# A change to a kernel

A Trainium2 kernel in Tile for eight cores. Each change is traced through the code before it is run; then its result is given, and at the end why.

## The inputs

From the reference program:

~~~python
D_MODEL = 2048
BATCH = 1
SEQ = 256
DEPTH = 2
CHUNK = 64
Q_BLOCK = 128
SB_HEADS = 8
SB_HEAD_DIM = 128
SB_WIDTH = SB_HEADS * SB_HEAD_DIM
MLA_HEADS = 8
MLA_NOPE = 128
MLA_ROPE = 64
MLA_V = 128
MLA_Q_LORA = 768
MLA_KV_LORA = 512
ROPE_THETA = 10000.0
D_FF = 5632
CONV_WIDTH = 3
EPS = 1e-6
IN_SPLITS = [SB_WIDTH, SB_WIDTH, SB_WIDTH, MLA_Q_LORA, MLA_KV_LORA, MLA_ROPE, D_MODEL, D_MODEL]
IN_COLS = int(sum(IN_SPLITS))
kernel_name = "hybrid_stickbreak_mla_convffn"
_drawn_inputs = setup_float32
def setup_float32(seed: int = 0) -> dict:
    key = jax.random.key(0)
    ks = jax.random.split(key, 20)
    f32 = jnp.float32
    def w(k, shape, fan_in):
        return jax.random.normal(k, shape, f32) * (fan_in ** -0.5)
    def gain(k, shape):
        return 1.0 + 0.02 * jax.random.normal(k, shape, f32)
    return {
        "x": jax.random.normal(ks[0], (BATCH, SEQ, D_MODEL), f32),
        "norm1_g": gain(ks[1], (DEPTH, D_MODEL)),
        "w_in": w(ks[2], (DEPTH, D_MODEL, IN_COLS), D_MODEL),
        "b_gate": 0.02 * jax.random.normal(ks[3], (DEPTH, 2 * D_MODEL), f32),
        "q_norm_g": gain(ks[4], (DEPTH, MLA_Q_LORA)),
        "w_uq": w(ks[5], (DEPTH, MLA_Q_LORA, MLA_HEADS * (MLA_NOPE + MLA_ROPE)), MLA_Q_LORA),
        "kv_norm_g": gain(ks[6], (DEPTH, MLA_KV_LORA)),
        "w_ukv": w(ks[7], (DEPTH, MLA_KV_LORA, MLA_HEADS * (MLA_NOPE + MLA_V)), MLA_KV_LORA),
        "w_proj_sb": w(ks[8], (DEPTH, SB_WIDTH, D_MODEL), SB_WIDTH),
        "w_proj_mla": w(ks[9], (DEPTH, MLA_HEADS * MLA_V, D_MODEL), MLA_HEADS * MLA_V),
        "w_out": w(ks[10], (DEPTH, D_MODEL, D_MODEL), D_MODEL),
        "norm2_g": gain(ks[11], (DEPTH, D_MODEL)),
        "w_up": w(ks[12], (DEPTH, D_MODEL, 2 * D_FF), D_MODEL),
        "conv_w": w(ks[13], (DEPTH, CONV_WIDTH, 2 * D_FF), CONV_WIDTH),
        "conv_b": 0.02 * jax.random.normal(ks[14], (DEPTH, 2 * D_FF), f32),
        "w_down": w(ks[15], (DEPTH, D_FF, D_MODEL), D_FF),
        "final_g": gain(ks[16], (D_MODEL,)),
    }
def setup_float32(seed=0):
    import zlib
    import numpy as np
    out = dict(_drawn_inputs(seed))
    spreads = {}
    factors = {'norm1_g': 4.087,
     'b_gate': 8.0,
     'q_norm_g': 8.0,
     'kv_norm_g': 8.0,
     'norm2_g': 2.808,
     'conv_b': 2.821,
     'final_g': 2.899}
    for name, (base, spread) in spreads.items():
        noise = np.random.default_rng([zlib.crc32(name.encode()), seed]).standard_normal(out[name].shape)
        drawn = base * np.exp(spread * noise) if base else spread * noise
        out[name] = __import__('jax').numpy.asarray(drawn.astype(out[name].dtype))
    for name, factor in factors.items():
        out[name] = (out[name] * factor).astype(out[name].dtype)
    return out
def setup_inputs():
    return {k: jnp.asarray(v).astype(jnp.bfloat16) for k, v in setup_float32(0).items()}
~~~

## The kernel

This version passes the check below. Parts that the changes do not touch are left out, as marked.

~~~python
import numpy as np
import concourse.bass as bass
from concourse import mybir
BF = mybir.dt.bfloat16
F16 = mybir.dt.float16
F32 = mybir.dt.float32
U16 = mybir.dt.uint16
ACTF = mybir.ActivationFunctionType
ALU = mybir.AluOpType
AX = mybir.AxisListType
D = 2048
SEQ = 256
T = 128
NT = 16
FF = 704
# ... lines 16 to 43 left out
def kernel(tc, ins, outs):
    nc = tc.nc
    out = outs[0]
    V, A, PE = nc.vector, nc.scalar, nc.tensor
    pid = nc.sync.partition_id()
    A.preload_act_table_set("natural_log_exp_and_others")
    x_in = ins["x"]
    table = nc.inline_tensor(rope_table(), "ropetab")
    import contextlib
    es = contextlib.ExitStack()
    with es:
        cst = es.enter_context(tc.sbuf_pool(name="cst", bufs=1))
        wp = es.enter_context(tc.sbuf_pool(name="wp", bufs=1))
        ex = es.enter_context(tc.sbuf_pool(name="ex", bufs=1))
# ... lines 58 to 84 stand in the diff
        nc.scalar.dma_start(out=grow[:], in_=ins["norm1_g"][0].rearrange("(r c) -> r c", c=128))
        prow = cst.tile([128, 128], BF, name="prow")
        V.memset(prow[:], 0.0)
        rope = cst.tile([64, 512], F32, name="rope")
        def load_params():
            G = nc.gpsimd
            p2 = G.partition_id()
            ld = lambda d, s: G.dma_start(out=d, in_=s)
            ld(prow[30:32, 0:96], ins["q_norm_g"][:, :])
            ld(prow[32:34, 64:128], ins["kv_norm_g"][:, :])
            ld(rope[:], table[:, :])
            ld(xown[:], x_in[0].rearrange("(h p) c -> p h c", p=128)[:, :, bass.ds(p2 * 256, 256)])
            ld(prow[16:18, :], ins["norm1_g"][1, bass.ds(p2 * 256, 256)].rearrange("(r c) -> r c", c=128))
            ld(prow[18:22, :], ins["norm2_g"].rearrange("l (r c) -> (l r) c", c=128))
            ld(prow[22:26, :], ins["b_gate"][:, bass.ds(p2 * 256, 256)].rearrange("l (r c) -> l r c", c=128))
            ld(prow[26:30, :], ins["b_gate"][:, bass.ds(p2 * 256 + D, 256)].rearrange("l (r c) -> l r c", c=128))
# ... lines 101 to 107 stand in the diff
                   ins["conv_b"][:, bass.ds(main, 640)].rearrange("l (r c) -> l r c", c=128))
                ld(prow[116:122, which * 64:which * 64 + 64],
                   ins["conv_w"][:, :, bass.ds(rest, 64)].rearrange("l t c -> (l t) c"))
                ld(prow[122:124, which * 64:which * 64 + 64], ins["conv_b"][:, bass.ds(rest, 64)])
        W = {}
        def load_win_c(l):
            w = ins["w_in"][l].rearrange("(t p) c -> p t c", p=128)
            m1 = w4([128, NT, 96], f"m1_{l}")
            load(m1[:], w[:, :, bass.ds(pid * 96 + OFF[3], 96)])
            m2 = w4([128, NT, 128], f"m2_{l}")
            load(m2[:, :, 64:128], w[:, :, bass.ds(pid * 64 + OFF[4], 64)])
            load(m2[:, :, 0:64], w[:, :, OFF[5]:OFF[5] + 64])
            W["m1", l], W["m2", l] = m1, m2
        def load_win_qkv(l):
            w = ins["w_in"][l].rearrange("(t p) c -> p t c", p=128)
# ... lines 123 to 126 left out
        def load_u(l):
# ... lines 128 to 135 left out
            W["ukv", l] = t
        def load_gates(l):
            w = ins["w_in"][l].rearrange("(t p) c -> p t c", p=128)
            for g in range(2):
                for kh in range(2):
                    t = w4([128, 8, 256], f"g{g}{kh}_{l}")
                    load(t[:], w[:, kh * 8:kh * 8 + 8, bass.ds(pid * 256 + OFF[6 + g], 256)])
                    W["g", g, kh, l] = t
        def load_mid(l):
            for n in ("w_proj_sb", "w_proj_mla"):
                t = w4([128, 8, 256], f"{n}_{l}")
                load(t[:], ins[n][l].rearrange("(t p) c -> p t c", p=128))
                W[n, l] = t
            for kh in range(2):
                t = w4([128, 8, 256], f"wo{kh}_{l}")
# ... lines 151 to 160 stand in the diff
                t = w4([128, D], f"dn{k}_{l}") if k > 0 else dn0
                if k > 0:
                    load(t[:], ins["w_down"][l, k * 128 - 64:k * 128 + 64, :])
                else:
                    load(t[64:128], ins["w_down"][l, 0:64, :])
                W["dn", k, l] = t
        G = nc.gpsimd
        identt = cst.tile([128, 128], F32, name="identf")
        G.memset(identt[:], 0.0)
# ... lines 170 to 175 stand in the diff
        load_win_qkv(0)
        load_gates(0)
        load_mid(0)
        load_up(0)
        identf = identt[:]
        identb = cst.tile([128, 128], BF, name="identb")
        V.tensor_copy(identb[:], identf)
        ident16 = cst.tile([128, 128], F16, name="ident16")
        V.tensor_copy(ident16[:], identf)
        negtri = cst.tile([128, 128], F16, name="negtri")
        G.memset(negtri[:], -1.0)
        G.affine_select(out=negtri[:], in_=negtri[:], compare_op=ALU.is_ge, fill=0.0, base=0,
                        pattern=[[-1, 128]], channel_multiplier=1)
        maskb = cst.tile([128, 128], BF, name="maskb")
# ... lines 190 to 198 left out
        onesf = cst.tile([128, 128], F32, name="onesf")
# ... lines 200 to 211 left out
        par = cst.tile([128, 128], F32, name="par")
# ... lines 213 to 215 left out
        xres = cst.tile([128, 2, SEQ], F32, name="xres")
        C0, C1 = 3 * T + 4, 2 * T + 4
        evc, evs, evm, evq, evx, evd = {}, {}, {}, {}, {}, {}
        for h in range(2):
# ... lines 220 to 223 left out
            evx[h] = ex.tile([128, 8, 2 * T + 2], F16, name=f"evx{h}")
# ... lines 225 to 228 left out
        shared = [t[:] for d in (evc, evs, evm, evx) for t in d.values()]
        cc = es.enter_context(tc.collective(replica_groups=GROUPS, shared_outs=shared, sems=28))
        sem_i = [0]
        def send(dst, src, pattern, kind="repeat"):
            s = cc.sems[sem_i[0]]
            sem_i[0] += 1
            inc = cc.remote_dma_broadcast_einops(dst.bitcast(U16), src.bitcast(U16), remote_sem=s, **{kind: pattern})
            cc.wait_inc(s, inc, acquire=[dst])
        def bcast(ap, n, k):
            return ap.unsqueeze(1).broadcast_to([n, k, T])
        def rstd_from(ss, n, name):
            r = sb.tile([128, 1], F32, name=name, tag="rcol", bufs=8)
            A.activation(r[:], ss, ACTF.Ln, bias=epsb[n])
            A.activation(r[:], r[:], ACTF.Exp, scale=-0.5)
# ... lines 243 to 249 stand in the diff
            PE.matmul(p[:, 0:k], onesf[:], dg[:, 0:k], start=True, stop=True)
# ... lines 251 to 270 stand in the diff
                V.tensor_tensor(lo[h][:, b * 4:b * 4 + 4], xg[:], hi[h][:, b * 4:b * 4 + 4], ALU.subtract)
            rcol[h] = rstd_from(ss[:], D, f"rc0{h}")
            rbc[h] = row_bcast([(rcol[h], D)], f"rbc0{h}")
        def stage_own(h):
            p = at_ps(BF, (128, 2, T), name="xop")
            for j in range(2):
                PE.transpose(p[:, j], xown[:, h, j * 128:(j + 1) * 128], identb[:])
            A.copy(xres[:, :, h * T:(h + 1) * T], p[:])
        def hT(l, h, t):
            if l == 0:
                return hi[h][:, t]
            return evx[h][:, t // 2, (t % 2) * T:(t % 2) * T + T]
        S = {}
        def st_c(l, h):
            p = mm_ps("cps")
            for slot, key, m in ((0, "m1", 96), (1, "m2", 128)):
                w = W[key, l]
                for t in range(NT):
                    PE.matmul(p[0:m, slot], w[:, t], hT(l, h, t), start=t == 0, stop=t == NT - 1 and l == 1)
# ... lines 290 to 297 stand in the diff
            kv0 = 2 * T if l == 0 else T
            gq = par[0:96, 30 + l:31 + l]
# ... lines 300 to 307 stand in the diff
            if l == 0:
                V.scalar_tensor_tensor(pay[0:96, T:2 * T], t1[:], gq, pay[0:96, 0:T], ALU.mult, ALU.subtract)
            sp = sm_ps((128, 2), name="stc")
            PE.matmul(sp[:, 0:1], sq1[:], onesf[0:96, 0:1], start=True, stop=True)
            PE.matmul(sp[:, 1:2], sq2[64:128], onesf[64:128, 0:1], start=True, stop=True)
            cw = C0 if l == 0 else C1
            V.tensor_copy(pay[:, cw - 4:cw].bitcast(F32), sp[:])
            if l == 0:
                send(evc[h][:], pay[:, 0:cw], "R p f -> S p R f")
            else:
                send(evc[h][:, :, 0:cw], pay[:, 0:cw], "R p f -> S p R f")
            if h == 0:
# ... lines 320 to 327 stand in the diff
            V.tensor_tensor(kr[:, c], ka[:], kb[:], ALU.add)
        def st_qkv(l, h):
            p = mm_ps("qkvps")
            for n in range(2):
                w = W["qkv", n, l]
                for t in range(NT):
                    PE.matmul(p[:, n], w[:, t], hT(l, h, t), start=t == 0, stop=t == NT - 1)
            w = W["qkv", 2, l]
            for t in range(NT):
                PE.matmul(p[:, 2], hT(l, h, t), w[:, t], start=t == 0, stop=t == NT - 1)
            if h == 0:
                S["kT", l] = sb.tile([128, SEQ], F16, name=f"kT{l}", tag="kT", bufs=1)
                S["v", l] = sb.tile([128, 2, T], F16, name=f"v{l}", tag="v", bufs=1)
            q = sb.tile([128, T], F16, name="qT", tag="qT")
            S["qT", l, h] = q
            V.scalar_tensor_tensor(q[:], p[:, 0], float(128 ** -0.5), rbc[h][:, 0], ALU.mult, ALU.mult)
            V.tensor_tensor(S["kT", l][:, h * T:h * T + T], p[:, 1], rbc[h][:, 0], ALU.mult)
            V.tensor_scalar(S["v", l][:, h], p[:, 2], rcol[h][:], float(D ** 0.5), ALU.mult, ALU.mult)
        def st_sb(l, h):
            kT, v, q = S["kT", l], S["v", l], S["qT", l, h]
            nb = h + 1
            z = at_ps(name="z")
# ... lines 350 to 357 stand in the diff
            A.activation(ee[:, 0:nb], az[:, 0:nb], ACTF.Exp, scale=-1.0)
            A.activation(az[:, 0:nb], ee[:, 0:nb], ACTF.Ln, bias=1.0)
            V.scalar_tensor_tensor(sp[:, 0:nb], z[:, 0:nb], 0.0, az[:, 0:nb], ALU.max, ALU.add)
            for kb in range(nb):
                PE.matmul(z[:, kb], negtri[:], sp[:, kb], start=False, stop=True, skip_group_check=True)
                if kb < h:
                    PE.matmul(z[:, kb], negone[:], sp[:, h], start=False, stop=True, skip_group_check=True)
            A.activation(a[:, 0:nb], z[:, 0:nb], ACTF.Exp)
            o = at_ps(name="osb")
            for kb in range(nb):
                PE.matmul(o[:, 0], v[:, kb], a[:, kb], start=kb == 0, stop=kb == nb - 1)
            pay = sb.tile([128, T], F16, name="pays", tag="pays")
            V.tensor_copy(pay[:], o[:, 0])
            send(evs[h][:], pay[:], "R p f -> S p R f")
        def st_gate(l, h):
            p = mm_ps("gps")
            for g in range(2):
                for j in range(2):
# ... lines 376 to 382 stand in the diff
                for j in range(2):
                    c = g * 4 + l * 2 + j
                    A.activation(e[:, g * 2 + j], y[:, g * 2 + j], ACTF.Exp, scale=-1.0, bias=nbg[:, c:c + 1])
            V.tensor_scalar(e[:], e[:], 1.0, 1e19, ALU.add, ALU.min)
            A.activation(e[:], e[:], ACTF.Ln)
            A.activation(e[:], e[:], ACTF.Exp, scale=-1.0)
            S["gate", l, h] = e
        def st_u(l, h):
            ev = evc[h]
            cw = C0 if l == 0 else C1
            kv0 = 2 * T if l == 0 else T
            st = sb.tile([128, 2], F32, name="stc2", tag="stc2")
            V.tensor_reduce(st[:], ev[:, :, cw - 4:cw].bitcast(F32).rearrange("p r s -> p s r"), AX.X, ALU.add)
            rq = rstd_from(st[:, 0:1], 768, "rq")
# ... lines 397 to 400 left out
            for slot, c0, m in ((0, 0, 128), (1, 128, 64)):
                for r in range(8):
                    PE.matmul(p[0:m, slot], uq[:, r, c0:c0 + m], ev[:, r, 0:T], start=r == 0, stop=r == 7 and l == 1)
                    if l == 0:
                        PE.matmul(p[0:m, slot], uq[:, r, c0:c0 + m], ev[:, r, T:2 * T], start=False, stop=r == 7)
            for r in range(8):
                PE.matmul(p[:, 2], ukv[:, r, 0:128], ev[:, r, kv0:kv0 + T], start=r == 0, stop=r == 7)
            for r in range(8):
                PE.matmul(p[:, 3], ev[:, r, kv0:kv0 + T], ukv[:, r, 128:256], start=r == 0, stop=r == 7)
            if h == 0:
                S["kn", l] = sb.tile([128, SEQ], F32, name=f"kn{l}", tag="kn", bufs=1)
                S["vm", l] = sb.tile([128, 2, T], F16, name=f"vm{l}", tag="vm", bufs=1)
            c = slice(h * T, h * T + T)
            qn = sb.tile([128, T], F32, name="qn", tag="qn")
# ... lines 415 to 423 stand in the diff
            V.tensor_tensor(qb[0:32], qs[32:64], sinT[32:64, c], ALU.mult)
            V.tensor_tensor(qb[32:64], qs[0:32], sinT[0:32, c], ALU.mult)
            V.tensor_tensor(qr[:], qa[:], qb[:], ALU.add)
            S["qn", l, h], S["qr", l, h] = qn, qr
        def st_mla(l, h):
            nk = (h + 1) * T
            sc = 192 ** -0.5
            s = at_ps(F32, (128, 256), name="smla")
            PE.matmul(s[:, 0:nk], S["qn", l, h][:], S["kn", l][:, 0:nk], start=True, stop=False, skip_group_check=True)
            PE.matmul(s[:, 0:nk], S["qr", l, h][:], S["kr", l][:, 0:nk], start=False, stop=False, skip_group_check=True)
            PE.matmul(s[:, h * T:nk], chab[:, 0:128], chab[:, 128:256], start=False, stop=True, skip_group_check=True)
            m = sb.tile([128, 1], F32, name="m", tag="mx", bufs=4)
            V.tensor_reduce(m[:], s[:, 0:nk], AX.X, ALU.max)
            nm = sb.tile([128, 1], F32, name="nm", tag="nm", bufs=4)
            V.tensor_scalar(nm[:], m[:], -sc, None, ALU.mult)
            pr = sb.tile([128, 256], F16, name="pr", tag="pr")
            ls = sb.tile([128, 1], F32, name="ls", tag="ls", bufs=4)
            A.activation(pr[:, 0:nk], s[:, 0:nk], ACTF.Exp, bias=nm[:], scale=sc, accum_out=ls[:])
            rl = sb.tile([128, 1], F32, name="rl", tag="rl", bufs=4)
            V.reciprocal(rl[:], ls[:])
            V.tensor_scalar(pr[:, 0:nk], pr[:, 0:nk], rl[:], None, ALU.mult)
            pt = at_ps(F16, (128, 2, T), name="ptp")
            for kb in range(h + 1):
                PE.transpose(pt[:, kb], pr[:, kb * T:kb * T + T], ident16[:])
            pT = sb.tile([128, 2, T], F16, name="pT", tag="pT")
            V.tensor_copy(pT[:, 0:h + 1], pt[:, 0:h + 1])
            o = at_ps(name="omla")
            for kb in range(h + 1):
                PE.matmul(o[:, 0], S["vm", l][:, kb], pT[:, kb], start=kb == 0, stop=kb == h)
            pay = sb.tile([128, T], F16, name="paym", tag="paym")
            V.tensor_copy(pay[:], o[:, 0])
# ... lines 455 to 462 stand in the diff
                    for r in range(8):
                        PE.matmul(p[:, j], W[n, l][:, r, j * 128:j * 128 + 128], ev[h][:, r], start=r == 0, stop=r == 7)
                V.tensor_tensor(dst[:], p[:, 0:2], g[:, gi:gi + 2], ALU.mult)
            pay = sb.tile([128, 2, T], F16, name="payq", tag="payq")
            V.tensor_tensor(pay[:], tm[:], tn[:], ALU.add)
            send(evq[h], pay[:], "R p j f -> S p R j f")
        def x_update(l, h, p, gcol):
# ... lines 470 to 483 stand in the diff
            for j in range(2):
                for t in range(NT):
                    PE.matmul(p[:, j], W["out", t // 8, l][:, t % 8, j * 128:j * 128 + 128], evq[h][:, t // 2, t % 2],
                              start=t == 0, stop=t == NT - 1)
            x_update(l, h, p, 18 + 2 * l)
        def x_rstd(h, bc=True):
            st = sb.tile([128, 1], F32, name="xst", tag="xst")
            V.tensor_reduce(st[:], evx[h][:, :, 2 * T:2 * T + 2].bitcast(F32).rearrange("p r s -> p s r"), AX.X, ALU.add)
# ... lines 492 to 607 stand in the diff
~~~

## The check

Each version is built for the chip and then run in the instruction-level simulator with its race detector on. The run must end, and the outputs must be finite and agree with the reference within bounds. A version can fail by a data race, a semaphore race, a deadlock, NaN or inf, wrong values, a read of memory that it has not written, or a refusal by the build. The simulator fills memory that was never written with NaN and refuses most reads of bytes that still belong to an earlier tile. Tile gives a tile its slot at its first write; tiles of one tag take their slots in the order in which the code first writes them, while other ready work may be reordered; a deadlock over slots is found when the kernel is built. The race detector takes semaphore waits and drains, with what follows from them, as order. Queue order serves between TensorE's matmuls and transposes, except in the row-tile case below; on another engine it does not order a compute instruction's write after an earlier compute instruction's read, whatever the distance. It also counts as data races, when nothing orders them, two engines on one PSUM bank and 32-partition quadrant, reads included; two matmuls from different row tiles of one tiling mode into one bank and quadrant; and two Pool instructions in which different Q7 cores both read or both write the same 16 partitions, the cores being counted from each operand's start partition. A wait on an engine's compute instruction covers its earlier compute instructions. Most reads of SBUF or PSUM bytes last written under another tensor's name are refused, padding included.

## Change 1, to the kernel above

~~~diff
--- before.py
+++ after.py
@@ -58,27 +58,30 @@
         sb = es.enter_context(tc.sbuf_pool(name="sb", bufs=2))
         ps = es.enter_context(tc.psum_pool(name="ps", bufs=1))
         def mm_ps(name="mm"):
-            return ps.tile([128, 4, T], F32, name=name, tag="mm", bufs=6)
+            return ps.tile([128, 4, T], F32, name=name, tag="mm", bufs=3)
+        def ff_ps(name="ff"):
+            return ps.tile([128, 4, T], F32, name=name, tag="ff", bufs=3)
         def at_ps(dt=F32, shape=(128, 2, T), name="at"):
             return ps.tile(list(shape), dt, name=name, tag="at", bufs=2)
         def sm_ps(shape=(128, 256), dt=F32, name="sm"):
             return ps.tile(list(shape), dt, name=name, tag="at", bufs=2)
         hist = []
+        depth = [3]
         def load(dst, src, eng=None, chain=True):
             i = (eng or nc.sync).dma_start(out=dst, in_=src)
             if chain:
-                if len(hist) >= 3:
+                if len(hist) >= depth[0]:
                     tc.add_manual_dep(
-                        i.ins, hist[-3].ins.name,
+                        i.ins, hist[-depth[0]].ins.name,
                         mybir.DependencyInfo(mybir.DependencyClass.Sync, mybir.DependencyReason.DATA),
                         reason="limit queued loads")
                 hist.append(i)
             return i
-        def w4(shape, name, bufs=11):
-            return wp.tile(shape, BF, name=name, tag="w4", bufs=bufs)
+        def w4(shape, name, dt=BF):
+            return wp.tile(shape, dt, name=name, tag="w4", bufs=15)
         xtok = []
         for h in range(2):
-            xt = sb.tile([128, D], BF, name=f"xtok{h}", tag="A4", bufs=3)
+            xt = sb.tile([128, D], BF, name=f"xtok{h}", tag="A4", bufs=2)
             load(xt[:], x_in[0, h * T:(h + 1) * T, :])
             xtok.append(xt)
         grow = cst.tile([16, 128], BF, name="grow")
@@ -101,7 +104,7 @@
             ld(prow[34:36, :], ins["final_g"].rearrange("(r c) -> r c", c=128))
             for which in range(2):
                 base = p2 * FF + which * 5632
-                main, rest = (base, base + 640) if which == 0 else (base + 64, base)
+                main, rest = base + 64, base
                 ld(prow[36 + which * 30:66 + which * 30, :],
                    ins["conv_w"][:, :, bass.ds(main, 640)].rearrange("l t (r c) -> (l t) r c", c=128))
                 ld(prow[96 + which * 10:106 + which * 10, :],
@@ -151,10 +154,12 @@
                 load(t[:], ins["w_out"][l].rearrange("(t p) c -> p t c", p=128)[:, kh * 8:kh * 8 + 8])
                 W["out", kh, l] = t
         def load_up(l):
-            w = ins["w_up"][l].rearrange("(t p) (g c) -> p t g c", p=128, g=2)
-            for k in range(NT):
-                t = wp.tile([128, 2 * FF], BF, name=f"up{k}_{l}", tag="wu", bufs=16)
-                load(t[:].rearrange("p (g c) -> p g c", g=2), w[:, k, :, bass.ds(pid * FF, FF)])
+            w = ins["w_up"][l].rearrange("(t p) c -> p t c", p=128)
+            for k in range(8):
+                t = wp.tile([128, 2, 2 * FF], BF, name=f"up{k}_{l}", tag="wu", bufs=8)
+                load(t[:, :, 640:704], w[:, 2 * k:2 * k + 2, bass.ds(pid * FF, 64)], chain=False)
+                load(t[:, :, 0:640], w[:, 2 * k:2 * k + 2, bass.ds(pid * FF + 64, 640)])
+                load(t[:, :, 704:1408], w[:, 2 * k:2 * k + 2, bass.ds(pid * FF + 5632, 704)])
                 W["up", k, l] = t
         def load_down(l):
             for k in range(6):
@@ -170,6 +175,9 @@
         G.affine_select(out=identt[:], in_=identt[:], compare_op=ALU.not_equal, fill=1.0, base=0,
                         pattern=[[-1, 128]], channel_multiplier=1)
         xown = sb.tile([128, 2, 256], BF, name="xown", tag="xown", bufs=1)
+        lo = [w4([128, NT, T], f"lo{h}", F16) for h in range(2)]
+        for t in lo:
+            V.memset(t[:, 0, 0:2], 0.0)
         load_win_c(0)
         load_params()
         load_u(0)
@@ -243,7 +251,7 @@
             return r
         def row_bcast(cols, names):
             k = len(cols)
-            dg = sb.tile([128, 2, T], F32, name="dg", tag="s1", bufs=6)
+            dg = sb.tile([128, 2, T], F32, name="dg", tag="s1", bufs=5)
             for i, (c, n) in enumerate(cols):
                 V.tensor_scalar(dg[:, i], identf, c[:], float(n ** 0.5), ALU.mult, ALU.mult)
             p = sm_ps((128, 2, T), name="bcps")
@@ -251,20 +259,18 @@
             r = sb.tile([128, k, T], F32, name=names, tag=f"rb{k}", bufs=4 if k == 1 else 2)
             A.copy(r[:], p[:, 0:k])
             return r
-        rcol, rbc, hi, lo = {}, {}, {}, {}
+        rcol, rbc, hi = {}, {}, {}
         def stage_in(h):
             xt = xtok[h]
             ss = sb.tile([128, 1], F32, name="ss0", tag="ssc", bufs=4)
-            junk = sb.tile([128, D], F16, name="junk", tag="A4", bufs=3)
-            A.activation(junk[:], xt[:], ACTF.Square, accum_out=ss[:])
-            hi[h] = sb.tile([128, NT, T], F16, name=f"hi{h}", tag="HL", bufs=4)
-            lo[h] = sb.tile([128, NT, T], F16, name=f"lo{h}", tag="HL", bufs=4)
+            A.activation(lo[h][:].rearrange("p t f -> p (t f)"), xt[:], ACTF.Square, accum_out=ss[:])
+            hi[h] = sb.tile([128, NT, T], F16, name=f"hi{h}", tag="HL", bufs=2)
             for b in range(4):
                 p = at_ps(BF, (128, 4, T), name="xtp")
                 for i in range(4):
                     t = b * 4 + i
                     PE.transpose(p[:, i], xt[:, t * 128:(t + 1) * 128], identb[:])
-                xg = sb.tile([128, 4, T], F32, name="xg", tag="fe", bufs=2)
+                xg = sb.tile([128, 4, T], F32, name="xg", tag="cv", bufs=2)
                 g = g0[:, b * 4:b * 4 + 4].unsqueeze(2).broadcast_to([128, 4, T])
                 V.tensor_tensor(xg[:], p[:], g, ALU.mult)
                 A.copy(hi[h][:, b * 4:b * 4 + 4], xg[:])
@@ -290,8 +296,8 @@
                     if l == 0:
                         PE.matmul(p[0:m, slot], w[:, t], lo[h][:, t], start=False, stop=t == NT - 1)
             rb = rbc[h]
-            t1 = sb.tile([96, T], F32, name="t1", tag="s05", bufs=8)
-            t2 = sb.tile([128, T], F32, name="t2", tag="s05", bufs=8)
+            t1 = sb.tile([96, T], F32, name="t1", tag="s05", bufs=7)
+            t2 = sb.tile([128, T], F32, name="t2", tag="s05", bufs=7)
             V.tensor_tensor(t1[:], p[0:96, 0], rb[0:96, 0], ALU.mult)
             V.tensor_tensor(t2[:], p[:, 1], rb[:, 0], ALU.mult)
             pay = pay_c[h]
@@ -300,8 +306,8 @@
             gkv = par[64:128, 32 + l:33 + l]
             A.activation(pay[0:96, 0:T], t1[:], ACTF.Identity, scale=gq)
             A.activation(pay[64:128, kv0:kv0 + T], t2[64:128], ACTF.Identity, scale=gkv)
-            sq1 = sb.tile([96, T], F32, name="sq1", tag="s05", bufs=8)
-            sq2 = sb.tile([128, T], F32, name="sq2", tag="s05", bufs=8)
+            sq1 = sb.tile([96, T], F32, name="sq1", tag="s05", bufs=7)
+            sq2 = sb.tile([128, T], F32, name="sq2", tag="s05", bufs=7)
             A.activation(sq1[:], t1[:], ACTF.Square)
             A.activation(sq2[64:128], t2[64:128], ACTF.Square)
             V.scalar_tensor_tensor(pay[0:64, kv0:kv0 + T], t2[64:128], gkv, pay[64:128, kv0:kv0 + T], ALU.mult, ALU.subtract)
@@ -320,8 +326,8 @@
                 S["kr", l] = sb.tile([64, SEQ], F32, name=f"kr{l}", tag="kr", bufs=1)
             kr = S["kr", l]
             c = slice(h * T, h * T + T)
-            ka = sb.tile([64, T], F32, name="ka", tag="s05", bufs=8)
-            kb = sb.tile([64, T], F32, name="kb", tag="s05", bufs=8)
+            ka = sb.tile([64, T], F32, name="ka", tag="s05", bufs=7)
+            kb = sb.tile([64, T], F32, name="kb", tag="s05", bufs=7)
             V.tensor_tensor(ka[:], t2[0:64], cosT[:, c], ALU.mult)
             V.tensor_tensor(kb[0:32], t2[32:64], sinT[32:64, c], ALU.mult)
             V.tensor_tensor(kb[32:64], t2[0:32], sinT[0:32, c], ALU.mult)
@@ -350,8 +356,8 @@
             for kb in range(nb):
                 PE.matmul(z[:, kb], kT[:, kb * T:kb * T + T], q[:], start=kb == 0, stop=True, skip_group_check=True)
             PE.matmul(z[:, h], identb[:], maskb[:], start=False, stop=True, skip_group_check=True)
-            az = sb.tile([128, 2, T], F32, name="az", tag="s1", bufs=6)
-            ee = sb.tile([128, 2, T], F32, name="ee", tag="s1", bufs=6)
+            az = sb.tile([128, 2, T], F32, name="az", tag="s1", bufs=5)
+            ee = sb.tile([128, 2, T], F32, name="ee", tag="s1", bufs=5)
             sp = sb.tile([128, 2, T], F16, name="sp", tag="sp")
             a = sb.tile([128, 2, T], F16, name="a", tag="a")
             A.activation(az[:, 0:nb], z[:, 0:nb], ACTF.Abs)
@@ -376,7 +382,7 @@
                     for t in range(NT):
                         PE.matmul(p[:, g * 2 + j], W["g", g, t // 8, l][:, t % 8, j * 128:j * 128 + 128], hT(l, h, t),
                                   start=t == 0, stop=t == NT - 1)
-            y = sb.tile([128, 4, T], F32, name="gy", tag="fe", bufs=2)
+            y = sb.tile([128, 4, T], F32, name="gy", tag="cv", bufs=2)
             V.tensor_tensor(y[:], p[:], bcast(rbc[h][:, 0], 128, 4), ALU.mult)
             e = sb.tile([128, 4, T], F32, name="gate", tag="gate")
             for g in range(2):
@@ -415,9 +421,9 @@
             V.tensor_tensor(qn[:], p[:, 0], rb[:, 0], ALU.mult)
             V.tensor_tensor(S["kn", l][:, c], p[:, 2], rb[:, 1], ALU.mult)
             V.tensor_scalar(S["vm", l][:, h], p[:, 3], rk[:], float(512 ** 0.5), ALU.mult, ALU.mult)
-            qs = sb.tile([64, T], F32, name="qs", tag="s05", bufs=8)
-            qa = sb.tile([64, T], F32, name="qa", tag="s05", bufs=8)
-            qb = sb.tile([64, T], F32, name="qb", tag="s05", bufs=8)
+            qs = sb.tile([64, T], F32, name="qs", tag="s05", bufs=7)
+            qa = sb.tile([64, T], F32, name="qa", tag="s05", bufs=7)
+            qb = sb.tile([64, T], F32, name="qb", tag="s05", bufs=7)
             qr = sb.tile([64, T], F32, name="qr", tag="qr")
             V.tensor_tensor(qs[:], p[0:64, 1], rb[0:64, 0], ALU.mult)
             V.tensor_tensor(qa[:], qs[:], cosT[:, c], ALU.mult)
@@ -455,8 +461,8 @@
             send(evm[h][:], pay[:], "R p f -> S p R f")
         def st_proj(l, h):
             g = S["gate", l, h]
-            tm = sb.tile([128, 2, T], F32, name="tm", tag="s1", bufs=6)
-            tn = sb.tile([128, 2, T], F32, name="tn", tag="s1", bufs=6)
+            tm = sb.tile([128, 2, T], F32, name="tm", tag="s1", bufs=5)
+            tn = sb.tile([128, 2, T], F32, name="tn", tag="s1", bufs=5)
             for ev, n, dst, gi in ((evs, "w_proj_sb", tm, 0), (evm, "w_proj_mla", tn, 2)):
                 p = mm_ps("pps" + n)
                 for j in range(2):
@@ -470,14 +476,14 @@
             xr = xres[:, :, h * T:h * T + T]
             V.tensor_tensor(xr, p[:, 0:2], xr, ALU.add)
             pay = sb.tile([128, 2 * T + 2], F16, name="payx", tag="payx")
-            for j in range(2):
-                A.activation(pay[:, j * T:j * T + T], xres[:, j, h * T:h * T + T], ACTF.Identity, scale=par[:, gcol + j:gcol + j + 1])
-            sq = sb.tile([128, 2, T], F32, name="sqx", tag="s1", bufs=6)
+            sq = sb.tile([128, 2, T], F32, name="sqx", tag="s1", bufs=5)
             A.activation(sq[:], xr, ACTF.Square)
+            V.tensor_tensor(pay[:, 0:2 * T].rearrange("p (j t) -> p j t", j=2), xr,
+                            par[:, gcol:gcol + 2].unsqueeze(2).broadcast_to([128, 2, T]), ALU.mult)
             sp = sm_ps((128, 2), name="stx")
             for j in range(2):
                 PE.matmul(sp[:, 0:1], sq[:, j], onesf[:, 0:1], start=j == 0, stop=j == 1)
-            V.tensor_copy(pay[:, 2 * T:2 * T + 2].bitcast(F32), sp[:, 0:1])
+            A.copy(pay[:, 2 * T:2 * T + 2].bitcast(F32), sp[:, 0:1])
             send(evx[h][:], pay[:], "R p f -> S p R f")
         def st_out(l, h):
             p = mm_ps("ops")
@@ -492,116 +498,155 @@
             rcol[h] = rstd_from(st[:], D, "rcx")
             if bc:
                 rbc[h] = row_bcast([(rcol[h], D)], "rbcx")
+        CHUNKS = [((0, 0), (0, 1), (2, 0), (2, 1)), ((0, 2), (0, 3), (2, 2), (2, 3)), ((0, 4), (1, 0), (2, 4))]
         def st_up(l, h):
             x_rstd(h)
             if h == 0:
-                S["u", l] = sb.tile([128, 11, SEQ + 2], F16, name=f"u{l}", tag="HL", bufs=4)
+                S["u", l] = sb.tile([128, 11, SEQ + 2], F16, name=f"u{l}", tag="HL", bufs=2)
                 V.memset(S["u", l][:, :, 0:2], 0.0)
             u = S["u", l]
-            pp = [mm_ps("upps") for _ in range(3)]
-            for t in range(NT):
-                w = W["up", t, l]
-                for m in range(11):
-                    PE.matmul(pp[m // 4][:, m % 4], w[:, m * 128:m * 128 + 128], evx[h][:, t // 2, (t % 2) * T:(t % 2) * T + T],
-                              start=t == 0 and m % 4 == 0, stop=t == NT - 1, skip_group_check=True)
-            for b in range(3):
-                n = min(4, 11 - 4 * b)
-                V.tensor_tensor(u[:, 4 * b:4 * b + n, 2 + h * T:2 + h * T + T], pp[b][:, 0:n],
-                                bcast(rbc[h][:, 0], 128, n), ALU.mult)
-            cv = sb.tile([128, 11, T], F32, name="cv", tag="HL", bufs=4)
+            act = sb.tile([128, 6, T], F16, name="act", tag="act")
+            V.memset(act[0:64, 5], 0.0)
+            S["act", l, h] = act
             o = h * T
-            for m in range(11):
-                def col(tap, m=m):
-                    if m != 5:
-                        g, i = (0, m) if m < 5 else (1, m - 6)
-                        base = (96 + g * 10 + l * 5 if tap == 3 else 36 + g * 30 + (l * 3 + tap) * 5) + i
-                    else:
-                        base = 122 + l if tap == 3 else 116 + l * 3 + tap
-                    return par[:, base:base + 1]
-                A.activation(cv[:, m], u[:, m, o + 2:o + 2 + T], ACTF.Identity, scale=col(2), bias=col(3))
-                V.scalar_tensor_tensor(cv[:, m], u[:, m, o + 1:o + 1 + T], col(1), cv[:, m], ALU.mult, ALU.add)
-                V.scalar_tensor_tensor(cv[:, m], u[:, m, o:o + T], col(0), cv[:, m], ALU.mult, ALU.add)
-            act = sb.tile([128, 6, T], F16, name="act", tag="act")
-            V.memset(act[0:64, 0], 0.0)
-            e = sb.tile([128, 6, T], F32, name="fe", tag="fe", bufs=2)
-            A.activation(e[:, 0:5], cv[:, 0:5], ACTF.Exp, scale=-1.0)
-            A.activation(e[0:64, 5], cv[0:64, 5], ACTF.Exp, scale=-1.0)
-            for q in (e[:, 0:5], e[0:64, 5]):
-                V.tensor_scalar(q, q, 1.0, 1e19, ALU.add, ALU.min)
-                A.activation(q, q, ACTF.Ln)
-                A.activation(q, q, ACTF.Exp, scale=-1.0)
-            sg = sb.tile([128, 6, T], F32, name="sg", tag="fe", bufs=2)
-            V.tensor_tensor(sg[64:128, 0:6], cv[0:64, 0:6], e[0:64, 0:6], ALU.mult)
-            V.tensor_tensor(sg[0:64, 1:6], cv[64:128, 0:5], e[64:128, 0:5], ALU.mult)
-            V.tensor_tensor(act[:, 1:6], sg[:, 1:6], cv[:, 6:11], ALU.mult)
-            V.tensor_tensor(act[64:128, 0], sg[64:128, 0], cv[64:128, 5], ALU.mult)
-            S["act", l, h] = act
+            for b, chunk in enumerate(CHUNKS):
+                n = len(chunk)
+                p = ff_ps("upps")
+                for i, (kind, m) in enumerate(chunk):
+                    c0 = (0, 640, 768)[kind] + m * 128
+                    for t in range(NT):
+                        PE.matmul(p[:, i], W["up", t // 2, l][:, t % 2, c0:c0 + 128],
+                                  evx[h][:, t // 2, (t % 2) * T:(t % 2) * T + T], start=t == 0, stop=t == NT - 1)
+                V.tensor_tensor(u[:, 4 * b:4 * b + n, 2 + o:2 + o + T], p[:, 0:n], bcast(rbc[h][:, 0], 128, n), ALU.mult)
+                cv = sb.tile([128, 4, T], F32, name="cv", tag="cv", bufs=2)
+                for i, (kind, m) in enumerate(chunk):
+                    def col(tap, kind=kind, m=m):
+                        if kind != 1:
+                            g = kind // 2
+                            base = (96 + g * 10 + l * 5 if tap == 3 else 36 + g * 30 + (l * 3 + tap) * 5) + m
+                        else:
+                            base = 122 + l if tap == 3 else 116 + l * 3 + tap
+                        return par[:, base:base + 1]
+                    uu = u[:, 4 * b + i]
+                    A.activation(cv[:, i], uu[:, o + 2:o + 2 + T], ACTF.Identity, scale=col(2), bias=col(3))
+                    V.scalar_tensor_tensor(cv[:, i], uu[:, o + 1:o + 1 + T], col(1), cv[:, i], ALU.mult, ALU.add)
+                    V.scalar_tensor_tensor(cv[:, i], uu[:, o:o + T], col(0), cv[:, i], ALU.mult, ALU.add)
+                e = sb.tile([128, 2, T], F32, name="fe", tag="fe", bufs=2)
+                A.activation(e[:], cv[:, 0:2], ACTF.Exp, scale=-1.0)
+                V.tensor_scalar(e[:], e[:], 1.0, 1e19, ALU.add, ALU.min)
+                A.activation(e[:], e[:], ACTF.Ln)
+                A.activation(e[:], e[:], ACTF.Exp, scale=-1.0)
+                if b < 2:
+                    V.tensor_tensor(e[:], cv[:, 0:2], e[:], ALU.mult)
+                    V.tensor_tensor(act[:, 2 * b:2 * b + 2], e[:], cv[:, 2:4], ALU.mult)
+                else:
+                    sg = sb.tile([128, 2, T], F32, name="sg", tag="sg", bufs=1)
+                    V.tensor_tensor(sg[:, 0], cv[:, 0], e[:, 0], ALU.mult)
+                    V.tensor_tensor(sg[64:128, 1], cv[0:64, 1], e[0:64, 1], ALU.mult)
+                    V.tensor_tensor(act[:, 4], sg[:, 0], cv[:, 2], ALU.mult)
+                    V.tensor_tensor(act[64:128, 5], sg[64:128, 1], cv[64:128, 1], ALU.mult)
         def st_down(l, h):
             act = S["act", l, h]
-            pay = sb.tile([128, NT, T], F16, name="payd", tag="A4", bufs=3)
+            pay = sb.tile([128, NT, T], F16, name="payd", tag="A4", bufs=2)
             for b in range(4):
-                p = mm_ps("dps")
+                p = ff_ps("dps")
                 for i in range(4):
                     m = b * 4 + i
                     for k in range(6):
-                        PE.matmul(p[:, i], W["dn", k, l][:, m * 128:m * 128 + 128], act[:, k], start=k == 0, stop=k == 5)
+                        PE.matmul(p[:, i], W["dn", (k + 1) % 6, l][:, m * 128:m * 128 + 128], act[:, k], start=k == 0, stop=k == 5)
                 if b % 2:
                     V.tensor_copy(pay[:, b * 4:b * 4 + 4], p[:])
                 else:
                     A.copy(pay[:, b * 4:b * 4 + 4], p[:])
             send(evd[h], pay[:], "R p (S j) f -> S p R j f", "rearrange")
         def st_red(l, h):
-            p = mm_ps("rps")
-            for r in range(8):
-                PE.matmul(p[:, 0:2], ident16[:], evd[h][:, r], start=r == 0, stop=r == 7)
-            x_update(l, h, p, 16 if l == 0 else 34)
+            p = ff_ps("rps")
+            if l == 0:
+                for r in range(8):
+                    PE.matmul(p[:, 0:2], ident16[:], evd[h][:, r], start=r == 0, stop=r == 7)
+                x_update(l, h, p, 16)
+                return
+            for j in range(2):
+                PE.matmul(p[:, j], xres[:, j, h * T:h * T + T], identf, start=True, stop=False)
+                for r in range(8):
+                    PE.matmul(p[:, j], evd[h][:, r, j], ident16[:], start=False, stop=r == 7)
+            pay = sb.tile([128, 2 * T + 2], F16, name="payx", tag="payx")
+            sq = sb.tile([128, 2, T], F32, name="sqx", tag="s1", bufs=5)
+            st = sb.tile([128, 1], F32, name="stf", tag="xst")
+            A.activation(sq[:], p[:, 0:2], ACTF.Square, accum_out=st[:])
+            V.tensor_tensor(pay[:, 0:2 * T].rearrange("p (j t) -> p j t", j=2), p[:, 0:2], gfin[:], ALU.mult)
+            A.copy(pay[:, 2 * T:2 * T + 2].bitcast(F32), st[:])
+            send(evx[h][:], pay[:], "R p f -> S p R f")
         def st_final(h):
             x_rstd(h, bc=False)
-            ob = sb.tile([128, D], BF, name="ob", tag="A4", bufs=3)
-            for b in range(4):
-                p = at_ps(F16, (128, 4, T), name="fps")
-                for i in range(4):
-                    t = b * 4 + i
-                    PE.transpose(p[:, i], evx[h][:, t // 2, (t % 2) * T:(t % 2) * T + T], ident16[:])
-                V.tensor_scalar(ob[:, b * 512:(b + 1) * 512], p[:], rcol[h][:], float(D ** 0.5), ALU.mult, ALU.mult)
-            nc.sync.dma_start(out=out[0, h * T:(h + 1) * T, :], in_=ob[:])
-        for h in range(2):
-            stage_in(h)
+            rs = sb.tile([128, 1], F32, name="rsf", tag="rsf")
+            V.tensor_scalar(rs[:], rcol[h][:], float(D ** 0.5), None, ALU.mult)
+            ob = sb.tile([128, D], BF, name="ob", tag="A4", bufs=2)
+            V.tensor_scalar(ob[:, 0:1024].rearrange("p (r f) -> p r f", r=4), evx[h][:, 0:4, 0:2 * T], rs[:], None, ALU.mult)
+            nc.sync.dma_start(out=out[0, h * T:(h + 1) * T, 0:1024], in_=ob[:, 0:1024])
+            A.activation(ob[:, 1024:2048].rearrange("p (r f) -> p r f", r=4), evx[h][:, 4:8, 0:2 * T], ACTF.Identity, scale=rs[:])
+            nc.scalar.dma_start(out=out[0, h * T:(h + 1) * T, 1024:2048], in_=ob[:, 1024:2048])
+        def st_attn1(l, h):
+            if l == 1:
+                x_rstd(h)
+            st_c(l, h)
+            st_qkv(l, h)
+            st_sb(l, h)
+        def st_attn2(l, h):
+            st_u(l, h)
+            st_mla(l, h)
+        stage_in(0)
         pps = sm_ps((128, 128), BF, name="pps")
         PE.transpose(pps[:], prow[:], identb[:])
         V.tensor_copy(par[:], pps[:])
         V.tensor_scalar(nbg[:], par[:, 22:30], -1.0, None, ALU.mult)
+        st_c(0, 0)
+        stage_in(1)
+        st_qkv(0, 0)
+        st_c(0, 1)
+        st_sb(0, 0)
+        gfin = cst.tile([128, 2, T], F32, name="gfin")
         for l in range(2):
-            if l == 1:
+            st_attn2(l, 0)
+            if l == 0:
+                st_qkv(0, 1)
+                st_sb(0, 1)
+            else:
+                st_attn1(1, 1)
+            st_gate(l, 0)
+            st_attn2(l, 1)
+            if l == 0:
+                stage_own(0)
+                stage_own(1)
+            st_proj(l, 0)
+            st_gate(l, 1)
+            st_out(l, 0)
+            st_proj(l, 1)
+            load_down(l)
+            st_out(l, 1)
+            if l == 0:
+                depth[0] = 2
                 load_win_c(1)
                 load_u(1)
                 load_win_qkv(1)
+                gd = sb.tile([128, 2, T], F32, name="gd", tag="s1", bufs=5)
+                for j in range(2):
+                    V.tensor_scalar(gd[:, j], identf, par[:, 34 + j:35 + j], None, ALU.mult)
+                gp = sm_ps((128, 2, T), name="gfps")
+                PE.matmul(gp[:], onesf[:], gd[:], start=True, stop=True)
+                A.copy(gfin[:], gp[:])
+            st_up(l, 0)
+            st_down(l, 0)
+            st_red(l, 0)
+            if l == 0:
+                st_attn1(1, 0)
+            else:
+                st_final(0)
+            st_up(l, 1)
+            st_down(l, 1)
+            st_red(l, 1)
+            if l == 0:
                 load_gates(1)
                 load_mid(1)
                 load_up(1)
-                for h in range(2):
-                    x_rstd(h)
-            for h in range(2):
-                st_c(l, h)
-            for h in range(2):
-                st_qkv(l, h)
-                st_sb(l, h)
-                st_u(l, h)
-                st_mla(l, h)
-            for h in range(2):
-                st_gate(l, h)
-                if l == 0:
-                    stage_own(h)
-            load_down(l)
-            for h in range(2):
-                st_proj(l, h)
-            for h in range(2):
-                st_out(l, h)
-            for h in range(2):
-                st_up(l, h)
-            for h in range(2):
-                st_down(l, h)
-            for h in range(2):
-                st_red(l, h)
-        for h in range(2):
-            st_final(h)
+        st_final(1)
~~~

### Trace

**Step 1. Hunks in order.**
- Pools: "mm" 6→3 bufs, new "ff" 3; chain distance `depth`; "w4" 11→15 with a dtype argument; "A4" 3→2.
- `load_params`: gate `main, rest` becomes `base + 64, base`.
- `load_up`: 8 tiles `[128, 2, 1408]`, tag "wu" 8, three DMAs each.
- `lo` moves to "w4" as F16, with an early memset.
- "s1" 6→5, "s05" 8→7, "HL" 4→2; `xg`, `gy` move to tag "cv".
- `x_update`: one Vector multiply for the payload, ScalarE copy for the statistic.
- `st_up` by `CHUNKS`; `st_down` reads `W["dn", (k + 1) % 6, l]`; `st_red` transposes in layer 1; `st_final` without transposes.
- Main order: halves and layers interleaved; `gfin` is new.

**Step 2. PSUM banks.** A tile `[128, 4, T]` F32 is 4·128·4 = 2048 B, one bank. 3 + 3 + 2 = 8 banks, the whole PSUM, as 6 + 2 was.

**Step 3. w4 slots: can the start wedge?** First writes: lo0, lo1, m1, m2, uq, ukv (its own `W["ukv", l] = t`; the exact u tiles are unprinted, taken as two), qkv×3, g×4 = 13, proj_sb 14, proj_mla 15. `wo0_0` is the 16th, while code position is still before `stage_in(0)`. It needs lo0's slot, freed after `st_c(0,0)`. That stage needs xtok (loaded first), m1, m2 (ahead in the sync queue) and `par` from GpSimd DMAs: nothing behind the blocked load. lo1 is freed by `st_c(0,1)`, which needs the same. The sync queue then moves on to `load_up(0)`.
 Later: `load_down(0)` wants 5 slots, freed by m1, m2, u and qkv of layer 0, all used earlier in the code. After `st_out(0,1)`: dn 5 + win_c, u, qkv 7 = 12 live. After `st_red(0,1)`: dn is finished, 7 + gates 4 + mid 4 = 15, exactly full at most. `load_down(1)` takes slots of m1_1 and the rest, last used by `st_attn1(1,1)` and `st_attn2(1,1)`, both earlier. No cycle.

**Step 4. Other tags.** HL: hi0, hi1, then u0 after `st_gate(0,0)` and `st_gate(0,1)`, then u1; never three live at a first write. A4: xt0, xt1, payd00, payd01, payd10, ob0, payd11, ob1; each predecessor by two is consumed earlier in code. s05: t1, t2, sq1, sq2, ka, kb are six live of 7. s1: az, ee or tm, tn plus dg, at most three of 5. The single-buffer kT, v, kr, kn, vm of layer 1 are first written after `st_sb(0,1)` and `st_mla(0,1)`, which precede them. rb1: at most three of 4. `cv`, `fe`, `sg` are consumed within a chunk.

**Step 5. Column mapping.** Tile columns 0:640 are gate `pid*FF + 64…`, 640:704 the first 64 gate columns, 704:1408 the up columns. Offsets `(0, 640, 768)`: chunk (1,0) covers 640:768, that is gate rest on partitions 0–63 and up rest on 64–127. (2,0) starts at 768, up base + 64. The parameters: `main = base + 64`, `rest = base` for both; rest rows 116:124 put gate in columns 0:64 and up in 64:128. Agrees.
 `col`: kind 2, m=4, l=1, tap 2 gives 36 + 30 + 25 + 4 = 95, just under 96; bias rows 96..115. Agrees.
 `act` slot k (0..4) holds hidden 64 + 128k; `dn` k+1 was loaded from row `(k+1)*128 - 64`. Slot 5 pairs with dn0 on 64:128; `act[0:64, 5]` is zeroed. The zeroing of dn0's lower half is unprinted, but its load is unchanged.

**Step 6. Unwritten bytes in chunk 2?** n = 3, so `p[:, 3]` and `cv[:, 3]` stay unwritten. Reads: `p[:, 0:n]`, `cv[:, 0:2]`, `cv[:, 2]`, `cv[64:128, 1]`. None touches index 3. The halo: h=1 reads u columns 128, 129, written by h=0 (2..129); h=0 reads the memset 0:2.

**Step 7. Accumulation groups.** Each `p[:, i]` runs t = 0..15 to completion before the next start. The Trainium skill's PSUM page says `first_mm` clears bits, not data, so finished columns survive. In `st_red(1)`, j=0 (identity pass plus r=0..7) closes before j=1 starts.

**Step 8. Layer-1 reduction.** `xres[:, j, …]` is the stationary operand and identf moving: out is [token, d], F32 with F32. Then evd (F16) against ident16 adds the partial sums. Squares with `accum_out` give a per-token sum over p's 256 columns. The 3-D operand with an accumulator is new; the skill says results add along the free dimension, so 256 values are expected. `gfin` = onesf.T @ diag(par[:,34+j]) puts g on every row. `evx[h][t, r, j*128+d]` lands at column r·256 + j·128 + d: `ob` halves r 0–3 and 4–7 are right. `gfin` is written at l=0 and bound before `st_red(1, …)`.

**Step 9. lo as scratch.** Square of xt goes to lo in F16 (values of some tens), then the subtract overwrites all four blocks. Same tile, so WAW is tracked; st_c reads only after.

**Step 10. Semaphores.** Sends per (l, h): evc, evs, evm, evq, evx, evd, evx = 7; ×4 = 28 = `sems=28`. Each used once.

**Step 11. Does a remote write overtake a reader under the new order?** 
- evx[0] by `st_red(0,0)`: the sender waited for evd[0] from every core, each sent after that core's act, hence after its `st_up` reads. 
- evs[0] by `st_sb(1,0)`: follows every core's evx[0], which follows its `st_proj(0,0)` evq. 
- evc[0] by `st_c(1,0)`: every core's `st_u(0,0)` precedes its evm; evd[0], if a view of evc[0], was read before that core's evx. 
- evx[h] by `st_out(1,h)`: needs all evq[h], which depend on each core's gate, and through evs and evc on its qkv and c reads. 
 The definitions of evq and evd are unprinted; at 8·2·128 elements each exceeds evs and evm (8·128, from their send pattern), and a cross-half alias would upset this.

**Step 12. Legality.** `sg[64:128, 1]` takes both inputs from partition 0, then `act[64:128, 5]` both from 64: same quadrant each. F32 bitcast at byte 512 of payx is aligned. No GpSimd touches PSUM.

**Step 13. Space.** w4 +16384; A4 −4096; HL −2·5696 = −11392; fe −4096; cv +4096; s1 −1024; s05 −512; sg +1024; gfin +1024; rsf about +128. Net about +1.5 KB. The full sum depends on unprinted tiles, so it cannot be formed; a rough total lies near the usable 208 KiB. It stays open.

**Step 14. Weighing.** Nothing printed breaks. The riskiest new access is the layer-1 send into evc[0] and evs[0] before half 1 of layer 0 is done, closed by the evx acquire ahead of `st_attn1(1, 0)`. Space is the leading residual risk, then an unseen alias. The forecast is that it passes.

Verdict before the run: it passes the check (chance of passing: 77 in 100).

### Result

The version passed the check.

## Why change 1 passed

A near version deadlocked:

~~~text
concourse.bass_interp.DeadlockException: Deadlock detected!
Tile act_2880 (needed by I-2881, InstMemset from kernel.py::507) is waiting for a slot of tag 'act' (without tag= or offset=, a tile's tag is its name) of pool 'sb' (bufs=2); all of that tag's slots are held by act_1274, act_1798.
Tile xg_287 (needed by I-288, InstTensorTensor from kernel.py::273) is waiting for a slot of tag 'cv' of pool 'sb' (bufs=2); all of that tag's slots are held by xg_269, xg_278.
[cut]
~~~

From that version to this one:

~~~diff
--- before.py
+++ after.py
@@ -177,4 +177,6 @@
         xown = sb.tile([128, 2, 256], BF, name="xown", tag="xown", bufs=1)
         lo = [w4([128, NT, T], f"lo{h}", F16) for h in range(2)]
+        for t in lo:
+            V.memset(t[:, 0, 0:2], 0.0)
         load_win_c(0)
         load_params()
~~~

The riskiest place is the moved `lo`, which now shares "w4" (15 slots) with weights whose first readers come after `lo` is needed. The deciding rule is Tile's slot rule, given with the check: a slot comes at the first write, and tiles of one tag are first written in code order. The `w4([128, NT, T], f"lo{h}", F16)` call reserves nothing. `V.memset(t[:, 0, 0:2], 0.0)` is the first write, placed before `load_win_c(0)`, so `lo` takes two slots and `wo0_0` waits for one. `st_c(0, 0)` releases lo0 without needing `wo0_0`.

Without the memset, lo0's first write is the Square in `stage_in`, behind m1, m2, two u tiles, three qkv, four gates and four mid tiles. That is 15, counting the left-out u and qkv tiles as their uses suggest. No slot frees: `st_c` reads m1 and m2 together with `lo[h][:, t]`, the qkv and gate matmuls read `hi`, whose later blocks wait for an `xg` slot, and the u and mid tiles are read only with data sent after those stages.

The message fits. xg_269 and xg_278 hold "cv" and xg_287 waits, because each `xg` is released only after the subtract into `lo`, which has no slot. The "act" wait is likely downstream. The "w4" entry itself is not among the shown lines. The build finds this deadlock, so nothing reaches a chip.

The trace in hindsight. The forecast was right. Step 3 decided it: it puts lo0 and lo1 first in "w4", makes `wo0_0` the 16th, and sees that `st_c(0,0)` frees lo0. It never quotes the memset that makes this order true. Step 9 treats the Square as `lo`'s scratch write without asking which write takes the slot. Step 13's "rsf about +128" is false: two buffers padded to 32 bytes give 64. Step 14's "riskiest new access", the layer-1 sends, is not where the near version broke. Step 3 rests on left-out u and qkv tiles, step 11 on the unprinted evq and evd, and step 13's "near the usable 208 KiB" is a guess. The pass settles the space and alias doubts for the build and the simulator only.

To carry over. When a scratch tile moves into a tag shared with preloaded weights, find its first write, not its tile() call, and count how many tiles of that tag are written earlier and cannot be released until the scratch has been used.
